# A change to a kernel

A Trainium2 kernel in raw Bass. Each change is traced through the code before it is run; then its result is given, and at the end why.

## The inputs

From the reference program:

~~~python
D_MODEL = 1024
BATCH = 1
SEQ = 512
DEPTH = 1
GRID_W = 64
CTX_LEN = 256
N_HEADS = 8
QK_NOPE_DIM = 64
QK_ROPE_DIM = 32
V_HEAD_DIM = 64
Q_LORA_RANK = 384
KV_LORA_RANK = 256
ROPE_THETA = 10000.0
CONV_DIM = 512
CONV_WIDTH = 3
D_FF = 2816
Q_BLOCK = 128
EPS = 1e-6
ATTN_DIM = N_HEADS * V_HEAD_DIM
KV_END = KV_LORA_RANK
KR_END = KV_END + QK_ROPE_DIM
Q_END = KR_END + Q_LORA_RANK
CX_END = Q_END + CONV_DIM
CB_END = CX_END + CONV_DIM
CC_END = CB_END + CONV_DIM
GA_END = CC_END + D_MODEL
GC_END = GA_END + D_MODEL
IN_COLS = GC_END
kernel_name = 'hybrid_mla_shortconv_convffn_dit_block'
_drawn_inputs = setup_inputs
def setup_inputs(seed: int = 0) -> dict:
    key = jax.random.key(seed)
    ks = jax.random.split(key, 24)
    L, D = DEPTH, D_MODEL
    def nrm(k, shape, fan_in, gain=1.0):
        return jax.random.normal(k, shape, jnp.float32) * (gain * fan_in ** -0.5)
    def norm_gain(k, shape):
        return 1.0 + 0.05 * jax.random.normal(k, shape, jnp.float32)
    def bias(k, shape):
        return 0.02 * jax.random.normal(k, shape, jnp.float32)
    return {
        'x': jax.random.normal(ks[0], (BATCH, SEQ, D), jnp.float32),
        'c': jax.random.normal(ks[1], (BATCH, D), jnp.float32),
        'ctx': jax.random.normal(ks[2], (BATCH, CTX_LEN, D), jnp.float32),
        'c_ctx': jax.random.normal(ks[3], (D,), jnp.float32),
        'w_ada': nrm(ks[4], (L, D, 6 * D), D, 0.5),
        'b_ada': bias(ks[5], (L, 6 * D)),
        'norm1_g': norm_gain(ks[6], (L, D)),
        'w_in': nrm(ks[7], (L, D, IN_COLS), D),
        'q_norm_g': norm_gain(ks[8], (L, Q_LORA_RANK)),
        'kv_norm_g': norm_gain(ks[9], (L, KV_LORA_RANK)),
        'w_uq': nrm(ks[10], (L, Q_LORA_RANK, N_HEADS * (QK_NOPE_DIM + QK_ROPE_DIM)), Q_LORA_RANK),
        'w_ukv': nrm(ks[11], (L, KV_LORA_RANK, N_HEADS * (QK_NOPE_DIM + V_HEAD_DIM)), KV_LORA_RANK),
        'conv_w': nrm(ks[12], (L, CONV_WIDTH, CONV_DIM), CONV_WIDTH),
        'conv_b': bias(ks[13], (L, CONV_DIM)),
        'w_attn_out': nrm(ks[14], (L, ATTN_DIM, D), ATTN_DIM),
        'w_conv_out': nrm(ks[15], (L, CONV_DIM, D), CONV_DIM),
        'w_o': nrm(ks[16], (L, D, D), D),
        'norm2_g': norm_gain(ks[17], (L, D)),
        'w_up': nrm(ks[18], (L, D, 2 * D_FF), D),
        'ffn_conv_w': nrm(ks[19], (L, CONV_WIDTH, 2 * D_FF), CONV_WIDTH),
        'ffn_conv_b': bias(ks[20], (L, 2 * D_FF)),
        'w_down': nrm(ks[21], (L, D_FF, D), D_FF),
        'final_g': norm_gain(ks[22], (D,)),
    }
def setup_inputs(seed=0):
    import zlib
    import numpy as np
    out = dict(_drawn_inputs(seed))
    spreads = {}
    factors = {'ctx': 8.0,
     'c_ctx': 4.159,
     'norm1_g': 3.045,
     'q_norm_g': 8.0,
     'kv_norm_g': 8.0,
     'w_uq': 4.16,
     'conv_b': 26.147,
     'norm2_g': 3.579,
     'ffn_conv_b': 8.0}
    for name, (base, spread) in spreads.items():
        noise = np.random.default_rng([zlib.crc32(name.encode()), seed]).standard_normal(out[name].shape)
        drawn = base * np.exp(spread * noise) if base else spread * noise
        out[name] = __import__('jax').numpy.asarray(drawn.astype(out[name].dtype))
    for name, factor in factors.items():
        out[name] = (out[name] * factor).astype(out[name].dtype)
    return out
~~~

## The kernel

This version passes the check below. Parts that the changes do not touch are left out, as marked.

~~~python
from contextlib import ExitStack
import numpy as np
import concourse.bass as bass
from concourse import mybir
F32 = mybir.dt.float32
F32R = mybir.dt.float32r
ACT = mybir.ActivationFunctionType
ALU = mybir.AluOpType
AX = mybir.AxisListType
P = 128
D = 1024
T = 512
C = 256
K = T + C
GRID_W = 64
HEADS = 8
NOPE, ROPE, VDIM = 64, 32, 64
QK = NOPE + ROPE
QR, KVR = 384, 256
CONV = 512
FF = 2816
# ... lines 22 to 31 left out
QT, KVT, CT, FT = QR // P, KVR // P, CONV // P, FF // P
TT, CTT, KT = T // P, C // P, K // P
SCALE = float(QK) ** -0.5
HALVES = ((0, T // 2), (T // 2, T))
SLOTS = 4
RAW = 2
# ... lines 38 to 41 left out
R_KVG = R_QG + QT
# ... lines 43 to 74 left out
def build(nc, x, c, ctx, c_ctx, w_ada, b_ada, norm1_g, w_in, q_norm_g, kv_norm_g, w_uq, w_ukv, conv_w,
# ... lines 76 to 78 left out
    with stack:
        def sem(name):
            return stack.enter_context(nc.semaphore(name))
        def sb(name, shape, dt=F32, scope=stack):
            return scope.enter_context(nc.sbuf_tensor(name, shape, dt))
# ... lines 84 to 88 left out
        work = sb("work", [P, 6, T])
        tab = sb("tab", [P, T])
# ... lines 91 to 106 left out
        chi = sb("chi", [P, DT, C], F32R, scope=early)
        clo = sb("clo", [P, DT, C], F32R, scope=early)
# ... lines 109 to 111 left out
        xnT = sb("xnT", [P, DT, K], scope=early)
# ... lines 113 to 124 left out
        cqhi = sb("cqhi", [P, QT, T], F32R, scope=cq)
        cqlo = sb("cqlo", [P, QT, T], F32R, scope=cq)
        krot = sb("krot", [P, K], scope=cq)
        krot2 = sb("krot2", [P, T], scope=cq)
        qtmp = sb("qtmp", [P, T], scope=cq)
        cx0 = sb("cx0", [P, T], scope=cq)
# ... lines 131 to 133 left out
        ckhi = sb("ckhi", [P, KVT, K], F32R, scope=att)
        cklo = sb("cklo", [P, KVT, K], F32R, scope=att)
        khi = sb("khi", [P, 2, K], F32R, scope=att)
        klo = sb("klo", [P, 2, K], F32R, scope=att)
        vs = sb("vs", [P, KT, HEADS, 2 * VDIM], F32R, scope=att)
        pr = ExitStack()
        ckraw = sb("ckraw", [P, KVT, K], scope=pr)
        pr.close()
        prob = sb("prob", [P, 2, K], scope=att)
# ... lines 143 to 172 left out
        ps = stack.enter_context(nc.psum_tensor("ps", [P, 8, BANK], F32))
        def wide(bank):
            return ps[:, bank:bank + 2, :].rearrange("p b n -> p (b n)")[:, 0:K]
# ... lines 176 to 190 left out
        S = {}
        def s(name):
            if name not in S:
                S[name] = sem(name)
            return S[name]
# ... lines 196 to 235 left out
        def headed_raw(slot, g):
            v = raw[:, slot % RAW, 0:g * QK].rearrange("p (g n) -> p g n", n=QK)
            r = v[:, :, NOPE:QK].rearrange("p g (a h j) -> p g a h j", a=2, h=2)
            return [v, r[:, :, :, 1, :], r[:, :, :, 0, :]]
        def headed(t, slot, g):
            v = t[:, slot, 0:g * P].rearrange("p (g n) -> p g n", n=P)
            r = v[:, :, QK:P].rearrange("p g (a h j) -> p g a h j", a=2, h=2)
            return [v[:, :, 0:QK], r[:, :, :, 0, :], r[:, :, :, 1, :]]
        def views(u, slot):
            if isinstance(u, int) and u in U_UQ:
                return headed_raw(slot, 2 * QT), headed(whi, slot, 2 * QT), headed(wlo, slot, 2 * QT)
# ... lines 247 to 258 left out
        def key_hi(act, u, slot):
            arrived(act, u, slot)
            wait(act, w_used, u - SLOTS + 1)
            for r, h in zip(headed_raw(slot, DT // 2), key_parts(key_tiles(whi, slot), NOPE)):
                if h.shape[-1] == ROPE:
                    r = r[:, :, NOPE:QK]
                ins = nc.scalar.activation(h, r, ACT.Copy)
            ins.then_inc(w_hi, 1)
            act.wait_ge(w_hi, u + 1)
            nc.scalar.activation(key_tiles(wlo, slot)[:, :, NOPE:P], key_tiles(whi, slot)[:, :, NOPE:P], ACT.Copy).then_inc(s("kr_both"), 1)
        def key_lo(pool, u, slot):
            wait(pool, w_used, u - SLOTS + 1)
            nc.gpsimd.memset(key_tiles(whi, slot)[:, :, 0:NOPE].bitcast(F32), 0.0).then_inc(s("kr_zero"), 1)
            pool.wait_ge(w_hi, u + 1)
            pool.wait_ge(s("kr_zero"), u - U_KR + 1)
            for r, h, l in zip(headed_raw(slot, DT // 2), key_parts(key_tiles(whi, slot), NOPE), key_parts(key_tiles(wlo, slot), 0)):
                if h.shape[-1] == ROPE:
                    r = r[:, :, NOPE:QK]
                ins = nc.gpsimd.tensor_tensor(out=l, in0=r, in1=h.bitcast(F32), op=ALU.subtract)
            ins.then_inc(w_lo, 1)
        def split_hi(act, u, slot, free=None):
            arrived(act, u, slot)
            wait(act, w_used, u - SLOTS + 1 if free is None else free)
            rv, hv, _ = views(u, slot)
            for n, (r, h) in enumerate(zip(rv, hv)):
                ins = nc.scalar.activation(h, r, ACT.Copy)
            ins.then_inc(w_hi, 1)
        def split_lo(e, u, slot, engine=None):
            e.wait_ge(w_hi, u + 1)
            rv, hv, lv = views(u, slot)
            for r, h, l in zip(rv, hv, lv):
                ins = (engine or nc.gpsimd).tensor_tensor(out=l, in0=r, in1=h.bitcast(F32), op=ALU.subtract)
            ins.then_inc(w_lo, 1)
        def used(e, u):
            e.wait_ge(w_used, u + 1)
        def query_ready(e, h):
            if h % 2 == 0:
                e.wait_ge(s("q_ps"), h // 2 + 1)
            else:
                used(e, U_UQ[h // 2])
        flat = work[:].rearrange("p a n -> p (a n)")
        sqk = [flat[:, m * K:(m + 1) * K] for m in range(2)]
        def qval(h):
            return (qtmp[:], work[:, 3, :])[h % 2]
        def probs(g):
            if g % 3 < 2:
                return prob[:, g % 3, :]
            return flat[:, 2 * T:2 * T + K]
        kraw = flat[:, 2 * T + K:2 * T + 2 * K]
        def exp_sum(g, n=1):
            return small[:, 18 + g % 8:18 + g % 8 + n]
        def inv_sum(g):
            return small[:, 8 + g % TT:9 + g % TT]
        k_rms, k_inv = small[:, 8:8 + KT], small[:, 18:18 + KT]
        q_rms = small[:, 4:4 + TT]
        q_scale = small[:, 26:26 + TT]
# ... lines 315 to 320 stand in the diff
            return (U_CX0, U_CC0)[n] if 3 * j + n < 2 else U_CONV + 3 * j + n - 2
        def latent_parts(k):
            return ((lkhi[:, k, :], lklo[:, k, :], raw[:, k % RAW, 0:KVR]),
                    (lqhi[:, k % 3, :], lqlo[:, k % 3, :], raw[:, k % RAW, KVR:KVR + QR]))
        def stream(n):
            return (n, 0, T, hhi, hlo, 0) if n < DT else (n - DT, T, K, chi, clo, 1)
        G = flat[:, 0:4 * P].rearrange("p (g n) -> p g n", n=P)
        rinv_rows = flat[:, 3 * T:4 * T]
        first_x, first_ctx = flat[:, 4 * T:5 * T], flat[:, 5 * T:6 * T]
        def first_part(k):
            return adaraw[:, k // 2, k % 2 * T:(k % 2 + 1) * T]
        def context_part(k):
            return parts[:, k, :]
        def tile_of(t, slot, k, n=P):
            return t[:, slot, k * n:(k + 1) * n]
        def mm3(pe, o, l, r, start, stop):
            pe.matmul(o, l[0], r[0], start=start, stop=False)
            pe.matmul(o, l[0], r[1], start=False, stop=False)
            return pe.matmul(o, l[1], r[0], start=False, stop=stop)
        def project(pe, o, slot, hi, lo, kt=DT, k0=0, start=True, stop=True):
            for k in range(kt):
                last = mm3(pe, o, (tile_of(whi, slot, k0 + k), tile_of(wlo, slot, k0 + k)),
                           (hi[:, k, :], lo[:, k, :]), start and k == 0, stop and k == kt - 1)
            return last
        def xn2(t):
            return flat[:, t % 3 * D:(t % 3 + 1) * D]
        def out_slot(k):
            return (whi[:, k, :], wlo[:, k, :]) if k < SLOTS else (ohi[:, k - SLOTS, :], olo[:, k - SLOTS, :])
        def h2_in(k):
            return ps[:, k // 4 * 2:k // 4 * 2 + 2, k % 4 * P:(k % 4 + 1) * P]
        def h2_v(k):
            return h2v[:, k, :].rearrange("p (t n) -> p t n", n=P)
        block = stack.enter_context(nc.Block())
        @block.sync
        def _(sp):
# ... lines 356 to 358 left out
            small_loads = [
                (0, R_N2 - 16, norm2_g.rearrange("(r n) -> r n", n=P), DT),
                (0, R_FG - 16, final_g.rearrange("(r n) -> r n", n=P), DT),
                (0, R_QG - 16, q_norm_g.rearrange("(r n) -> r n", n=P), QT),
# ... lines 363 to 405 left out
            sp.dma_start(tab[64:P, :], rope_tab).then_inc(s("tab_loaded"), 16)
            for n in range(2):
                u = U_KR + n
                kr = raw[:, u % RAW, 0:DT // 2 * QK].rearrange("p (k n) -> p k n", n=QK)
                load(sp, u, u % SLOTS, [(kr[:, k:k + 2, :], rows_of(w_in, 4 * n + k, 4 * n + k + 2, KR_END - QK, QK)) for k in (0, 2)])
            def query_load(m):
                slot = U_UQ[m] % SLOTS
                view = raw[:, slot % RAW, 0:2 * QT * QK].rearrange("p (k h n) -> p k h n", k=QT, n=QK)
                load(sp, U_UQ[m], slot, [(view[:, :, h, :], rows_of(w_uq, 0, QT, (2 * m + h) * QK, QK)) for h in (0, 1)])
# ... lines 415 to 423 left out
            ukv = w_ukv.rearrange("(k p) (h n) -> p k h n", p=P, n=NOPE + VDIM)
            slot = U_V % SLOTS
            load(sp, U_V, slot, [(raw[:, slot % RAW, k * 512:(k + 1) * 512].rearrange("p (h n) -> p h n", n=VDIM),
                                  ukv[:, k, :, NOPE:]) for k in range(KVT)])
            slot = U_N % SLOTS
            load(sp, U_N, slot, [(raw[:, slot % RAW, k * 512:(k + 1) * 512].rearrange("p (h n) -> p h n", n=NOPE),
                                  ukv[:, k, :, 0:NOPE]) for k in range(KVT)])
# ... lines 431 to 477 left out
        def _(pool):
# ... lines 479 to 490 left out
            def first_context_add(k):
                pool.wait_ge(s("ctx_part"), k + 1)
                wait(pool, s("first_ctx"), k - 1)
                nc.gpsimd.tensor_tensor(out=first_ctx, in0=context_part(0) if k == 1 else first_ctx, in1=context_part(k),
                                        op=ALU.add).then_inc(s("first_ctx"), 1)
# ... lines 496 to 508 left out
            for h in range(HEADS):
                pool.wait_ge(s("q_hi"), h + 1)
                nc.gpsimd.tensor_tensor(out=qlo[0:QK, h, :], in0=qval(h)[0:QK, :], in1=qhi[0:QK, h, :].bitcast(F32),
# ... lines 512 to 516 left out
            def keys_split(h):
                pool.wait_ge(s("k_raw"), h // 2 * 2 + 2)
                wait(pool, s("s_ps"), TT * (h - 1))
                src = kraw[h % 2 * NOPE:(h % 2 + 1) * NOPE, :]
                if h > 0:
                    nc.gpsimd.tensor_scalar(khi[0:NOPE, h % 2, :], src, 1.0, None, ALU.mult).then_inc(s("k_hi"), 1)
                if h % 2 == 0:
                    pool.wait_ge(s("k_hi"), h + 1)
                    nc.gpsimd.tensor_tensor(out=klo[0:NOPE, 0, :], in0=src, in1=khi[0:NOPE, 0, :].bitcast(F32),
# ... lines 526 to 581 left out
            for t in range(TT - 1):
                pool.wait_ge(s("y_scaled"), t + 1)
                nc.gpsimd.tensor_tensor(out=yo[:, t, :], in0=yo[:, t, :], in1=fgbc[:], op=ALU.mult).then_inc(s("y_gain"), 1)
            pool.wait_ge(s("x3_sum"), 2 * TT - 1)
            nc.gpsimd.tensor_tensor(out=yo[:, TT - 1, 0:512], in0=x2[:, TT - 1, 0:512], in1=fgbc[:, 0:512],
                                    op=ALU.mult).then_inc(s("y_part0"), 1)
        @block.scalar
        def _(act):
# ... lines 590 to 600 left out
            nc.scalar.activation(chl[:, :, 0:2], cvec[:], ACT.Copy).then_inc(s("chl_hi"), 1)
            nc.scalar.activation(small[:, 31:32], eps[:, 0:1], ACT.Sqrt)
            def upper_copy(t):
                act.wait_ge(s("xT_ps"), t + 1)
                nc.scalar.activation(xnT[:, 4:8, t * P:(t + 1) * P], ps[:, UPPER_BANK[t], :]
                                     .rearrange("p (k n) -> p k n", n=P), ACT.Copy).then_inc(s("xT_up"), 1)
# ... lines 607 to 614 left out
            def rinv_copy(t):
                act.wait_ge(s("rinv_ps"), t + 1)
                nc.scalar.activation(rinv_rows[:, t * P:(t + 1) * P], ps[:, 2, t * P:(t + 1) * P], ACT.Copy).then_inc(s("rinv_row"), 1)
            def ada_hi(u):
                split_hi(act, u, u % SLOTS)
            def mod_rows1(c_):
                used(act, 4 * c_ - 1)
                wait(act, s("cols1_ps"), c_ + 1)
                nc.scalar.activation(rows1[:], ps[0:4, 3, :], ACT.Copy).then_inc(s("rows1"), 1)
            def latent_hi(k):
                act.wait_ge(win_loaded[k % RAW], 32 * (k // RAW + 1))
                wait(act, s("win_used"), k - 2)
                for hi, lo, r in latent_parts(k):
                    ins = nc.scalar.activation(hi, r, ACT.Copy)
# ... lines 629 to 637 left out
            def context_scale(k):
                act.wait_ge(ada_loaded[k // 2], 32)
                nc.scalar.activation(context_part(k), first_part(k), ACT.Copy, scale=cvec[:, k, 1:2]).then_inc(s("ctx_part"), 1)
# ... lines 641 to 656 left out
            stream_hi(1)
            context_scale(6)
            context_scale(7)
            latent_hi(1)
            for c_ in range(1, CHUNKS):
                for u in range(4 * c_ - 4, 4 * c_):
                    ada_hi(u)
                mod_rows1(c_)
                for k in (2 * c_, 2 * c_ + 1):
                    latent_hi(k)
                    stream_hi(k)
                if c_ > 1:
                    upper_copy(TT + c_ - 2)
                if c_ < 3:
                    token_rms(TT + c_ - 1)
            for u in (U_KR, U_KR + 1):
                key_hi(act, u, u % SLOTS)
            def first_keys_raw(part):
                lo, hi = ((0, T), (T, K))[part]
                act.wait_ge(s("k_ps"), part + 1)
                nc.scalar.activation(kraw[:, lo:hi], ps[:, 6, 0:hi - lo], ACT.Copy).then_inc(s("k_raw"), 1)
            def keys_raw(pair):
                act.wait_ge(s("k_ps"), 2 * pair + 2)
                act.wait_ge(s("k_lo_even"), pair)
                act.wait_ge(s("k_lo_odd"), pair)
                nc.scalar.activation(kraw, wide(2 * (key_turn(pair) % 2)), ACT.Copy).then_inc(s("k_raw"), 2)
            for n in range(4):
                stream_hi(DT + n)
            for m in range(QT):
                act.wait_ge(s("lat_ps"), m + 1)
                nc.scalar.activation(work[:, 3 + m, :], ps[:, m, :], ACT.Square).then_inc(s("p_sq"), 1)
                nc.scalar.activation(cqhi[:, m, :], ps[:, m, :], ACT.Copy, scale=prm[:, R_QG + m:R_QG + m + 1]).then_inc(s("cq_hi"), 1)
                if m < 2:
                    stream_hi(DT + 4 + 2 * m)
                    stream_hi(DT + 5 + 2 * m)
            for u in U_UQ[0:2]:
# ... lines 693 to 699 stand in the diff
            for m in range(KVT):
                nc.scalar.activation(ckraw[:, m, :], wide(4 + 2 * m), ACT.Copy).then_inc(s("p_raw"), 1)
            split_hi(act, U_CX0, U_CX0 % SLOTS)
            def latent_rms():
                act.wait_ge(s("stat_ps"), 1)
                nc.scalar.activation(q_rms, ps[:, 6, 0:TT], ACT.Sqrt, bias=eps[:, 0:1], scale=1.0 / QR).then_inc(s("q_rms"), 1)
                nc.scalar.activation(k_rms, ps[:, 6, 8:8 + KT], ACT.Sqrt, bias=eps[:, 0:1], scale=1.0 / KVR).then_inc(s("k_rms"), 1)
                nc.scalar.activation(small[:, 31:32], eps[:, 0:1], ACT.Exp)
                split_hi(act, U_UQ[2], U_UQ[2] % SLOTS)
            def conv_x_copy(j):
                used(act, conv_unit(j, 0))
                wait(act, s("c_tap"), 2 * j)
                nc.scalar.activation(conv_x(j), ps[:, 7, :], ACT.Copy).then_inc(s("c_x"), 1)
            def conv_mid(j):
                act.wait_ge(s("c_prod"), j + 1)
                wait(act, s("z_lo"), j)
                nc.scalar.activation(conv_y, conv_x(j), ACT.Identity, bias=prm[:, R_CB + j:R_CB + j + 1],
                                     scale=prm[:, R_CW + CT + j:R_CW + CT + j + 1]).then_inc(s("c_mid"), 1)
            def conv_hi(j):
                act.wait_ge(s("c_z"), j + 1)
                act.wait_ge(s("s_ps"), TT * (2 * j + 2))
                nc.scalar.activation(qhi[:, 2 * j + 1, :], conv_y, ACT.Copy).then_inc(s("z_hi"), 1)
            for h in range(HEADS):
                query_ready(act, h)
                wait(act, s("q_lo"), h - 1)
                nc.scalar.activation(qval(h)[0:NOPE, :], ps[0:NOPE, QUERY_BANK[h % 3], :], ACT.Copy).then_inc(s("q_nope"), 1)
                act.wait_ge(s("q_rope"), 3 * h + 3)
                act.wait_ge(s("q_nope"), h + 1)
                nc.scalar.activation(qhi[0:QK, h, :], qval(h)[0:QK, :], ACT.Copy).then_inc(s("q_hi"), 1)
                if h == 0:
                    latent_rms()
                if h == 3:
                    conv_x_copy(0)
                if h in (1, 2, 4, 5):
                    u = {1: U_UQ[3], 2: U_CC0, 4: U_V, 5: U_N}[h]
                    split_hi(act, u, u % SLOTS)
                if 4 <= h < 4 + KVT:
                    act.wait_ge(s("ck_t"), h - 3)
                    nc.scalar.activation(ckhi[:, h - 4, :], ckraw[:, h - 4, :], ACT.Copy).then_inc(s("ck_hi"), 1)
            for n in range(2):
                split_hi(act, U_CONV + n, (U_CONV + n) % SLOTS)
            for kt in range(KT):
# ... lines 742 to 745 left out
                if kt == 3:
                    act.wait_ge(s("k_raw"), 2)
                    nc.scalar.activation(khi[0:NOPE, 0, :], kraw[0:NOPE, :], ACT.Copy).then_inc(s("k_hi"), 1)
# ... lines 749 to 755 left out
                nc.scalar.activation(vs[:, kt, :, 0:VDIM], ps[:, VALUE_BANK[kt], :].rearrange("p (h n) -> p h n", n=VDIM),
                                     ACT.Copy).then_inc(s("v_hi"), 1)
# ... lines 758 to 762 left out
            def output_part(h):
# ... lines 764 to 766 left out
                nc.scalar.activation(work[r, 0, :], ps[VDIM:P, 6, :], ACT.Copy).then_inc(s("o_part"), 1)
            def output_hi(h):
                r = slice((h % 2) * VDIM, (h % 2 + 1) * VDIM)
                act.wait_ge(s("o_val"), h + 1)
                nc.scalar.activation(qhi[r, h // 2 * 2, :], work[r, 0, :], ACT.Copy).then_inc(s("o_hi"), 1)
            exps(0)
            exps(1)
            for g in range(HEADS * TT):
# ... lines 775 to 779 left out
                nc.scalar.activation(pthi[:, 0:4, t * P:(t + 1) * P], ps[:, 4, :].rearrange("p (k n) -> p k n", n=P),
                                     ACT.Copy).then_inc(s("pt_hi"), 1)
                act.wait_ge(s("t_ps"), g + 1)
                nc.scalar.activation(pthi[:, 4:KT, t * P:(t + 1) * P], ps[:, 5, 0:K - 4 * P].rearrange("p (k n) -> p k n", n=P),
                                     ACT.Copy).then_inc(s("pt_hi"), 1)
# ... lines 785 to 802 left out
            for d in range(DT):
                b, w = 4 * (d % 2), 3 * (d % 2)
                for n in range(3):
# ... lines 806 to 813 left out
                    else:
                        act.wait_ge(s("m_sum"), d + 1)
                        nc.scalar.activation(mhi[:, d, :], work[:, w + 2, :], ACT.Copy).then_inc(s("m_hi"), 1)
# ... lines 817 to 831 left out
            def normed2(t):
                act.wait_ge(s("x2_rinv"), t + 1)
                nc.scalar.activation(xn2(t), x2[:, t, :], ACT.Copy, scale=small[:, 8 + t:9 + t]).then_inc(s("x2_xn"), 1)
            def h2_hi(n, i):
# ... lines 836 to 838 left out
                nc.scalar.activation(hhi[:, k, lo:hi], h2v[:, k, :], ACT.Copy).then_inc(s("h2_hi"), 1)
# ... lines 840 to 858 left out
            def up(i, first):
                for jj in range(2):
# ... lines 861 to 874 left out
                    nc.scalar.activation(at1(fhi, j), work[:, 3 * jj + 2, :], ACT.Copy).then_inc(s("f_hi"), 1)
# ... lines 876 to 884 left out
            for t in range(TT - 1):
# ... lines 886 to 893 left out
                nc.scalar.activation(yo[:, t, :], x2[:, t, :], ACT.Copy, scale=small[:, 8 + t:9 + t]).then_inc(s("y_scaled"), 1)
# ... lines 895 to 907 left out
            nc.scalar.activation(yo[:, t, 0:512], yo[:, t, 0:512], ACT.Copy, scale=small[:, 8 + t:9 + t]).then_inc(s("y_act"), 1)
        @block.vector
        def _(dve):
            dve.wait_ge(s("chl_hi"), 1)
            nc.vector.tensor_tensor(out=chl[:, :, 2:4], in0=cvec[:], in1=chl[:, :, 0:2].bitcast(F32), op=ALU.subtract).then_inc(s("chl_lo"), 1)
            nc.vector.tensor_tensor(out=sel[:], in0=ident[0:4, 0:2], in1=ident[0:4, 2:4], op=ALU.add).then_inc(s("chl_lo"), 1)
            def first_token(k):
                dve.wait_ge(ada_loaded[k // 2], 32)
                if k == 0:
                    nc.vector.tensor_scalar(ps[:, 3, :], first_part(k), cvec[:, k, 0:1], None, ALU.mult).then_inc(s("first_x"), 1)
                else:
                    dve.wait_ge(s("first_x"), k)
                    nc.vector.scalar_tensor_tensor(out=first_x if k == DT - 1 else ps[:, 3, :], in0=first_part(k),
                                                   scalar=cvec[:, k, 0:1], in1=ps[:, 3, :], op0=ALU.mult, op1=ALU.add).then_inc(s("first_x"), 1)
# ... lines 922 to 924 left out
            def token_scale(t, m, bank, done):
# ... lines 926 to 928 left out
                nc.vector.tensor_tensor(out=xnT[:, m:m + 4, t * P:(t + 1) * P], in0=ps[:, bank, :].rearrange("p (k n) -> p k n", n=P),
                                        in1=rows, op=ALU.mult).then_inc(s(done), 1)
# ... lines 931 to 934 left out
            def first_mods(j):
                dve.wait_ge(s("cols1_ps"), j + 1)
                nc.vector.tensor_scalar(shift[:, 0:1, j], ps[:, 3, j:j + 1], prm[:, R_BADA + j:R_BADA + j + 1], None,
                                        ALU.add).then_inc(s("mods1"), 1)
                nc.vector.tensor_scalar(gain[:, 0:1, j], ps[:, 3, 2 + j:3 + j], prm[:, R_N1 + j:R_N1 + j + 1],
                                        gain0[:, j:j + 1], ALU.mult, ALU.add).then_inc(s("mods1"), 1)
            def first_mods_context():
                dve.wait_ge(s("prm_ps"), 2)
                for j in range(2):
                    at = CTX_SUM_AT + j
                    nc.vector.tensor_scalar(shift[:, 1:2, j], ps[:, 7, at:at + 1], prm[:, R_BADA + j:R_BADA + j + 1], None,
                                            ALU.add).then_inc(s("mods1_ctx"), 1)
                    nc.vector.tensor_scalar(gain[:, 1:2, j], ps[:, 7, at + 2:at + 3], prm[:, R_N1 + j:R_N1 + j + 1],
                                            gain0[:, j:j + 1], ALU.mult, ALU.add).then_inc(s("mods1_ctx"), 1)
# ... lines 949 to 952 left out
            def token_norm(t):
# ... lines 954 to 956 left out
                nc.vector.tensor_scalar(xt[:, t % TT, :], xt[:, t % TT, :], small[:, 24 + t:25 + t], None, ALU.mult).then_inc(s("x_norm"), 1)
            def ada_lo(u):
                split_lo(dve, u, u % SLOTS, nc.vector)
            def mods1(c_):
                dve.wait_ge(s("cols1_ps"), c_ + 2)
                for j in range(2):
                    k = 2 * c_ + j
                    nc.vector.tensor_scalar(shift[:, :, k], ps[:, 3, 2 * j:2 * j + 2], prm[:, R_BADA + k:R_BADA + k + 1], None,
                                            ALU.add).then_inc(s("mods1"), 1)
                    nc.vector.tensor_scalar(gain[:, 0:2, k], ps[:, 3, 4 + 2 * j:6 + 2 * j], prm[:, R_N1 + k:R_N1 + k + 1],
                                            gain0[:, k:k + 1], ALU.mult, ALU.add).then_inc(s("mods1"), 1)
            def stream_value(n):
# ... lines 969 to 973 left out
                nc.vector.tensor_scalar(ht[:, n % 2, 0:hi - lo], xnT[:, k, lo:hi], gain[:, g, k:k + 1],
                                        shift[:, g, k:k + 1], ALU.mult, ALU.add).then_inc(s("h_t"), 1)
# ... lines 976 to 986 left out
            nc.vector.scalar_tensor_tensor(out=gain0[:], in0=prm[:, R_BADA + DT:R_BADA + 2 * DT], scalar=1.0, in1=prm[:, R_N1:R_N1 + DT],
                                           op0=ALU.add, op1=ALU.mult).then_inc(s("gain0"), 1)
# ... lines 989 to 1001 left out
            token_rinv(3)
            scale_up(1)
            scale_low(3)
            dve.wait_ge(s("gain0"), 1)
            for k in range(2):
                first_mods(k)
                stream_value(k)
                stream_lo(k)
            scale_up(2)
            scale_up(3)
            for c_ in range(1, CHUNKS):
                for u in range(4 * c_ - 4, 4 * c_):
                    ada_lo(u)
                if c_ == 2:
                    dve.wait_ge(s("prm_ps"), 2)
                    nc.vector.tensor_copy(prm[:, R_N2:R_END0], ps[:, 7, R_N2 - R_BADA:R_END0 - R_BADA]).then_inc(s("prm"), 1)
                    nc.vector.tensor_copy(prm[:, R_FW:R_END], ps[:, 7, R_FW:R_END]).then_inc(s("prm"), 1)
                    first_mods_context()
                mods1(c_)
                for k in (2 * c_, 2 * c_ + 1):
                    stream_value(k)
                    stream_lo(k)
                if c_ > 1:
                    lower_copy(TT + c_ - 2)
                if c_ < 3:
                    token_norm(TT + c_ - 1)
            for n in range(DT, 2 * DT):
                stream_value(n)
                stream_lo(n)
            for m in range(QT):
                dve.wait_ge(s("cq_hi"), m + 1)
                nc.vector.scalar_tensor_tensor(out=cqlo[:, m, :], in0=ps[:, m, :], scalar=prm[:, R_QG + m:R_QG + m + 1],
                                               in1=cqhi[:, m, :].bitcast(F32), op0=ALU.mult, op1=ALU.subtract).then_inc(s("cq_lo"), 1)
                if m >= 1:
                    dve.wait_ge(s("p_sq"), m + 1)
                    wait(dve, s("q_sum"), m - 1)
# ... lines 1038 to 1055 stand in the diff
                dve.wait_ge(s("kr"), 6 + 2 * b)
                nc.vector.tensor_tensor(out=klo[NOPE:QK, b, :], in0=kr, in1=khi[NOPE:QK, b, :].bitcast(F32),
                                        op=ALU.subtract).then_inc(s("kr"), 1)
            def value_lo(kt):
                dve.wait_ge(s("v_hi"), kt + 1)
                nc.vector.tensor_tensor(out=vs[:, kt, :, VDIM:], in0=ps[:, VALUE_BANK[kt], :].rearrange("p (h n) -> p h n", n=VDIM),
                                        in1=vs[:, kt, :, 0:VDIM].bitcast(F32), op=ALU.subtract).then_inc(s("v_lo"), 1)
            def keys_lo(h):
                dve.wait_ge(s("k_hi"), h + 1)
                nc.vector.tensor_tensor(out=klo[0:NOPE, 1, :], in0=kraw[NOPE:P, :], in1=khi[0:NOPE, 1, :].bitcast(F32),
                                        op=ALU.subtract).then_inc(s("k_lo_odd"), 1)
            for h in range(HEADS):
                r1, r2 = ps[NOPE:QK, QUERY_BANK[h % 3], :], work[NOPE:QK, 5, :]
                query_ready(dve, h)
                wait(dve, s("q_rope"), 3 * h)
                for n, (r, at) in enumerate(((r1, NOPE), (r2, QK))):
                    nc.vector.tensor_tensor(out=r, in0=ps[at:at + ROPE, QUERY_BANK[h % 3], :], in1=tab[at:at + ROPE, :],
                                            op=ALU.mult).then_inc(s("q_rope"), 1)
                dve.wait_ge(s("q_rope"), 3 * h + 2)
                wait(dve, s("q_lo"), h - 1)
                if h == 1:
                    dve.wait_ge(s("stat_ps"), 1)
                nc.vector.tensor_tensor(out=qval(h)[NOPE:QK, :], in0=r1, in1=r2, op=ALU.add).then_inc(s("q_rope"), 1)
                if h == 1:
                    dve.wait_ge(s("q_rms"), 1)
                    nc.vector.reciprocal(q_scale, q_rms).then_inc(s("q_rinv"), 1)
                    dve.wait_ge(s("k_rms"), 1)
# ... lines 1083 to 1090 stand in the diff
                    nc.vector.scalar_tensor_tensor(out=ckraw[:, m, :], in0=ckraw[:, m, :], scalar=prm[:, R_KVG + m:R_KVG + m + 1],
                                                   in1=wide(4), op0=ALU.mult, op1=ALU.mult).then_inc(s("ck_t"), 1)
                if h in (5, 6):
                    m = h - 5
                    dve.wait_ge(s("ck_hi"), m + 1)
                    nc.vector.tensor_tensor(out=cklo[:, m, :], in0=ckraw[:, m, :], in1=ckhi[:, m, :].bitcast(F32),
                                            op=ALU.subtract).then_inc(s("ck_lo"), 1)
            def conv_product(j):
                used(dve, conv_unit(j, 1))
                dve.wait_ge(s("c_x"), j + 1)
                nc.vector.tensor_tensor(out=conv_x(j), in0=ps[:, 7, :], in1=conv_x(j), op=ALU.mult).then_inc(s("c_prod"), 1)
            def conv_taps(j):
                dve.wait_ge(s("c_mid"), j + 1)
                nc.vector.scalar_tensor_tensor(out=conv_y[:, 1:T], in0=conv_x(j)[:, 0:T - 1], scalar=prm[:, R_CW + j:R_CW + j + 1],
                                               in1=conv_y[:, 1:T], op0=ALU.mult, op1=ALU.add).then_inc(s("c_tap"), 1)
                dve.wait_ge(s("c_tap"), 2 * j + 1)
                nc.vector.scalar_tensor_tensor(out=conv_y[:, 0:T - 1], in0=conv_x(j)[:, 1:T],
                                               scalar=prm[:, R_CW + 2 * CT + j:R_CW + 2 * CT + j + 1],
                                               in1=conv_y[:, 0:T - 1], op0=ALU.mult, op1=ALU.add).then_inc(s("c_tap"), 1)
            def conv_gate(j):
                dve.wait_ge(s("c_tap"), 2 * j + 2)
                used(dve, conv_unit(j, 2))
                nc.vector.tensor_tensor(out=conv_y, in0=ps[:, 7, :], in1=conv_y, op=ALU.mult).then_inc(s("c_z"), 1)
            conv_product(0)
            for kt in range(KT):
                value_lo(kt)
                if kt == 1:
                    conv_taps(0)
            def maxima(g):
                dve.wait_ge(s("s_ps"), g + 1)
                wait(dve, s("p_exp"), g - 3)
                top = ps[:, 2 * (turn(g) % 2) + 1, C:C + 1]
                nc.vector.reduce_max(top, wide(2 * (turn(g) % 2)), AX.X, negate=True).then_inc(s("nmax"), 1)
                dve.wait_ge(s("nmax"), g + 1)
                nc.vector.tensor_tensor(out=neg_bias(g), in0=top, in1=q_scale[:, g % TT:g % TT + 1], op=ALU.mult).then_inc(s("nbias"), 1)
            def normalize(g):
# ... lines 1127 to 1129 left out
                nc.vector.tensor_scalar(probs(g), probs(g), inv_sum(g), None, ALU.mult).then_inc(s("p_norm"), 1)
            def output_value(h):
                r = slice((h % 2) * VDIM, (h % 2 + 1) * VDIM)
                dve.wait_ge(s("o_part"), h + 1)
                nc.vector.tensor_tensor(out=work[r, 0, :], in0=ps[0:VDIM, 6, :], in1=work[r, 0, :], op=ALU.add).then_inc(s("o_val"), 1)
# ... lines 1135 to 1137 left out
            for g in range(HEADS * TT):
# ... lines 1139 to 1147 left out
                nc.vector.tensor_tensor(out=ptlo[:, 4:KT, t * P:(t + 1) * P],
                                        in0=ps[:, 5, 0:K - 4 * P].rearrange("p (k n) -> p k n", n=P),
# ... lines 1150 to 1161 left out
            def ada2_add(n):
                k, gg = n // 4, n % 4 * D
                dve.wait_ge(s(f"ada2_loaded{n % 3}"), 16 * (n // 3 + 1))
                if k == 0:
                    nc.vector.tensor_scalar(adacc[:, gg:gg + D], ada2[:, n % 3, :], cvec[:, k, 0:1], None, ALU.mult).then_inc(s("ada2_used"), 1)
                else:
                    dve.wait_ge(s("ada2_used"), n - 3)
                    nc.vector.scalar_tensor_tensor(out=adacc[:, gg:gg + D], in0=ada2[:, n % 3, :], scalar=cvec[:, k, 0:1],
                                                   in1=adacc[:, gg:gg + D], op0=ALU.mult, op1=ALU.add).then_inc(s("ada2_used"), 1)
            def gate_rows():
                dve.wait_ge(s("gbc_loaded"), 32)
                for n in range(4):
                    g = gbc[:, n // 2, n % 2 * 512:(n % 2 + 1) * 512]
                    dve.wait_ge(s("gbc_ps"), n + 1)
                    nc.vector.tensor_tensor(out=g, in0=ps[:, n, :], in1=g, op=ALU.add).then_inc(s("gbc_sum"), 1)
            for d in range(DT):
# ... lines 1178 to 1182 left out
                for n in range(2):
                    used(dve, U_MERGE + 3 * d + 2)
                    dve.wait_ge(s("g_sig"), 2 * d + n + 1)
                    nc.vector.tensor_tensor(out=work[:, w + n, :], in0=ps[:, b + 2 + n, :], in1=work[:, w + n, :],
                                            op=ALU.mult).then_inc(s("m_prod"), 1)
                dve.wait_ge(s("m_prod"), 2 * d + 2)
                wait(dve, s("m_lo"), d - 1)
                nc.vector.tensor_tensor(out=work[:, w + 2, :], in0=work[:, w, :], in1=work[:, w + 1, :],
                                        op=ALU.add).then_inc(s("m_sum"), 1)
# ... lines 1192 to 1195 left out
            nc.vector.tensor_tensor(out=mod[:, 3 * DT:5 * DT], in0=ps[:, 0, 0:2 * DT], in1=prm[:, R_BADA + 3 * DT:R_BADA + 5 * DT],
                                    op=ALU.add).then_inc(s("mods2"), 1)
            dve.wait_ge(s("mods2"), 1)
            nc.vector.scalar_tensor_tensor(out=gain[:, 2, :], in0=mod[:, 4 * DT:5 * DT], scalar=1.0, in1=prm[:, R_N2:R_N2 + DT],
                                           op0=ALU.add, op1=ALU.mult).then_inc(s("mods2"), 1)
            def residual(t, n):
# ... lines 1202 to 1206 left out
                nc.vector.tensor_tensor(out=ps[:, 2 * t + n, :], in0=ps[:, 2 * t + n, :], in1=gbc[:, 0, h], op=ALU.mult).then_inc(s("x2_mul"), 1)
                dve.wait_ge(s("x2_mul"), 2 * t + n + 1)
                nc.vector.tensor_tensor(out=x2[:, t, h], in0=ps[:, 2 * t + n, :], in1=x2[:, t, h], op=ALU.add).then_inc(s("x2_sum"), 1)
# ... lines 1210 to 1212 left out
            def h2_values(n, i):
# ... lines 1214 to 1218 left out
                nc.vector.tensor_scalar(h2_v(k), h2_in(k), gain[:, 2, k:k + 1], mod[:, 3 * DT + k:3 * DT + k + 1],
                                        ALU.mult, ALU.add).then_inc(s("h2_vd"), 1)
# ... lines 1221 to 1244 left out
            def up(i, first):
                for jj in range(2):
                    j = 2 * i + jj
                    for n in range(2):
                        u, p = work[:, 3 * jj + n, :], ps[:, (4 if first else 0) + 2 * jj + n, :]
                        dve.wait_ge(s("up_mid"), 2 * j + n + 1)
                        nc.vector.scalar_tensor_tensor(out=u[:, 1:T], in0=p[:, 0:T - 1], scalar=col(prm, R_FW + n * FT + j),
                                                       in1=u[:, 1:T], op0=ALU.mult, op1=ALU.add).then_inc(s("up_gate" if n == 0 else "up_val"), 1)
                        dve.wait_ge(s("up_gate" if n == 0 else "up_val"), 2 * j + 1)
                        nc.vector.scalar_tensor_tensor(out=u[:, 0:T - 1], in0=p[:, 1:T], scalar=col(prm, R_FW + 4 * FT + n * FT + j),
                                                       in1=u[:, 0:T - 1], op0=ALU.mult, op1=ALU.add).then_inc(s("up_gate" if n == 0 else "up_val"), 1)
# ... lines 1256 to 1259 left out
                    nc.vector.tensor_tensor(out=work[:, 3 * jj + 2, :], in0=work[:, 3 * jj, :], in1=work[:, 3 * jj + 1, :],
                                            op=ALU.mult).then_inc(s("f_prod"), 1)
# ... lines 1262 to 1267 left out
            def last_residual(t, n):
                h = slice(n * 512, (n + 1) * 512)
                dve.wait_ge(s("d_ps"), 2 * t + n + 1)
                nc.vector.tensor_tensor(out=ps[:, 2 * t + n, :], in0=ps[:, 2 * t + n, :], in1=gbc[:, 1, h], op=ALU.mult).then_inc(s("x3_mul"), 1)
                dve.wait_ge(s("x3_mul"), 2 * t + n + 1)
                nc.vector.tensor_tensor(out=x2[:, t, h], in0=ps[:, 2 * t + n, :], in1=x2[:, t, h], op=ALU.add).then_inc(s("x3_sum"), 1)
# ... lines 1274 to 1284 left out
            nc.vector.tensor_tensor(out=yo[:, t, h], in0=x2[:, t, h], in1=fgbc[:, h], op=ALU.mult).then_inc(s("y_part1"), 1)
# ... lines 1286 to 1288 left out
            nc.vector.tensor_scalar(yo[:, t, h], yo[:, t, h], small[:, 8 + t:9 + t], None, ALU.mult).then_inc(s("y_dve"), 1)
        @block.tensor
        def _(pe):
# ... lines 1292 to 1359 left out
            def latents(k, tiles):
                pe.wait_ge(s("win_lo"), k + 1)
                pe.wait_ge(s("h_lo"), k + 1)
                for m in tiles:
                    w = (tuple(t[:, k % 3, m * P:(m + 1) * P] for t in (lqhi, lqlo)) if m < QT else
                         tuple(t[:, k, (m - QT) * P:(m - QT + 1) * P] for t in (lkhi, lklo)))
# ... lines 1366 to 1368 left out
                    elif m == QT + KVT - 1:
# ... lines 1370 to 1382 left out
            every = range(QT + KVT)
# ... lines 1384 to 1413 left out
            for k in range(DT):
                u = U_KR + k // 4
                pe.wait_ge(s("h_lo"), DT + k + 1)
                for m in range(KVT):
                    last = mm3(pe, ps[:, 5 + 2 * m, 0:C], tuple(t[:, k, m * P:(m + 1) * P] for t in (lkhi, lklo)),
                               (chi[:, k, :], clo[:, k, :]), k == 0, k == DT - 1)
                    if k == DT - 1:
                        last.then_inc(s("lat_ps"), 1)
                last = key_pair(ps[:, 0, 0:C], u % SLOTS, k, chi, clo)
                if k % 4 == 3:
                    last.then_inc(w_used, 1)
            def latent_sums():
                pe.wait_ge(s("q_sum"), QT - 1)
                for t in range(TT):
                    pe.matmul(ps[:, 6, t:t + 1], work[:, 3, t * P:(t + 1) * P], ones[:, 0:1], start=True, stop=True)
                pe.wait_ge(s("k_ssq"), 1)
                for t in range(KT):
                    last = pe.matmul(ps[:, 6, 8 + t:9 + t], sqk[0][:, t * P:(t + 1) * P], ones[:, 0:1], start=True, stop=True)
                last.then_inc(s("stat_ps"), 1)
            def spread_inverse():
                pe.wait_ge(s("k_rinv"), 1)
                for t in range(KT):
                    last = pe.matmul(ps[:, 4 + t // TT, t % TT * P:(t % TT + 1) * P], k_inv[:, t:t + 1].to_broadcast([P, P]), ident[:],
                                     start=True, stop=True)
                last.then_inc(s("k_spread"), 1)
            def conv_piece(j, n, at, count):
                u = conv_unit(j, n)
                if at == 0:
                    unit(u)
                    if n > 0:
                        pe.wait_ge(s("c_x" if n == 1 else "c_prod"), j + 1)
                    elif j > 0:
                        pe.wait_ge(s("c_z"), j)
                for i in range(at, at + count):
                    k, term = i // 3, i % 3
                    last = pe.matmul(ps[:, 7, :], tile_of(wlo if term == 2 else whi, u % SLOTS, k),
                                     (hlo if term == 1 else hhi)[:, k, :], start=i == 0, stop=i == 3 * DT - 1)
                if at + count == 3 * DT:
                    last.then_inc(w_used, 1)
            pe.wait_ge(s("cq_lo"), QT)
# ... lines 1454 to 1460 stand in the diff
                for k in range(QT):
                    w = tuple(t[:, slot, (2 * k + h % 2) * P:(2 * k + h % 2 + 1) * P] for t in (whi, wlo))
                    last = mm3(pe, ps[:, QUERY_BANK[h % 3], :], w, (cqhi[:, k, :], cqlo[:, k, :]), k == 0, k == QT - 1)
                last.then_inc(s("q_ps") if h % 2 == 0 else w_used, 1)
                if h == 1:
                    pe.wait_ge(s("p_raw"), KVT)
                    latent_sums()
                if 1 <= h < 4:
                    conv_piece(0, 0, 8 * (h - 1), 8)
                if h == 2:
                    spread_inverse()
                if h >= 5:
                    conv_piece(0, 1, 8 * (h - 5), 8)
            def keys(pair, part):
                lo, hi = ((0, T), (T, K))[part]
                if pair == 0:
                    wait(pe, s("k_raw"), part)
                    o = ps[:, 6, 0:hi - lo]
                else:
                    o = ps[:, 2 * (key_turn(pair) % 2) + part, 0:hi - lo]
                    if part == 0:
                        turn_free(pe, key_turn(pair))
                for k in range(KVT):
                    w = tuple(t[:, k * 512 + pair * P:k * 512 + (pair + 1) * P] for t in (nhi, nlo))
                    last = mm3(pe, o, w, (ckhi[:, k, lo:hi], cklo[:, k, lo:hi]), k == 0, k == KVT - 1)
                last.then_inc(s("k_ps"), 1)
            pe.wait_ge(s("ck_lo"), KVT)
            pe.wait_ge(s("ck_t"), KVT)
            pe.wait_ge(s("kr"), 5)
            unit(U_V)
            def values(kt):
                slot = U_V % SLOTS
                wait(pe, s("v_lo"), kt - 3 if kt >= 4 else 0)
                for k in range(KVT):
                    last = mm3(pe, ps[:, VALUE_BANK[kt], :], (ckhi[:, k, kt * P:(kt + 1) * P], cklo[:, k, kt * P:(kt + 1) * P]),
                               (tile_of(whi, slot, k, 512), tile_of(wlo, slot, k, 512)), k == 0, k == KVT - 1)
# ... lines 1497 to 1510 left out
            def scores(g):
                h, t = g // TT, g % TT
                turn_free(pe, turn(g))
                if g == 0:
                    pe.wait_ge(s("q_lo"), HEADS)
                    pe.wait_ge(s("kr"), 9)
# ... lines 1517 to 1520 left out
                q = tuple(x_[0:QK, h, t * P:(t + 1) * P] for x_ in (qhi, qlo))
                for bank, lo, hi in ((1, T, K), (0, 0, T)):
                    last = mm3(pe, ps[:, 2 * (turn(g) % 2) + bank, 0:hi - lo], q,
                               (khi[0:QK, h % 2, lo:hi], klo[0:QK, h % 2, lo:hi]), True, True)
# ... lines 1525 to 1730 left out
~~~

## The check

Each version is built for the chip and then run in the instruction-level simulator with its race detector on. The run must end, and the outputs must be finite and agree with the reference within bounds. A version can fail by a data race, a semaphore race, a deadlock, NaN or inf, wrong values, a read of memory that it has not written, or a refusal by the build. The simulator fills memory that was never written with NaN and refuses most reads of bytes that still belong to an earlier tile.

## Change 1, to the kernel above

~~~diff
--- before.py
+++ after.py
@@ -315,6 +315,7 @@
         def neg_bias(g):
             return small[:, g % 4:g % 4 + 1]
         conv_y = tab[:]
+        kr_ctx = cx0[:, 0:C]
         def conv_x(j):
             return work[:, 1, :] if j else cx0[:]
         def conv_unit(j, n):
@@ -693,7 +694,7 @@
                 split_hi(act, u, u % SLOTS)
             used(act, U_KR + 1)
             nc.scalar.activation(krot2[NOPE:P, :], ps[0:NOPE, 3, :], ACT.Copy).then_inc(s("kr_low"), 1)
-            nc.scalar.activation(qtmp[NOPE:P, 0:C], ps[0:NOPE, 0, 0:C], ACT.Copy).then_inc(s("kr_low"), 1)
+            nc.scalar.activation(kr_ctx[NOPE:P, :], ps[0:NOPE, 0, 0:C], ACT.Copy).then_inc(s("kr_low"), 1)
             for m in range(KVT):
                 act.wait_ge(s("lat_ps"), QT + KVT + m + 1)
                 nc.scalar.activation(sqk[m], wide(4 + 2 * m), ACT.Square).then_inc(s("p_sq"), 1)
@@ -1038,18 +1039,18 @@
                     nc.vector.tensor_tensor(out=work[:, 3, :], in0=work[:, 3, :], in1=work[:, 3 + m, :], op=ALU.add).then_inc(s("q_sum"), 1)
             dve.wait_ge(s("p_sq"), QT + 2)
             nc.vector.tensor_tensor(out=sqk[0], in0=sqk[0], in1=sqk[1], op=ALU.add).then_inc(s("k_ssq"), 1)
+            kr, low = krot[NOPE:QK, :], krot2[NOPE:P, :]
             used(dve, U_KR + 1)
-            dve.wait_ge(s("tab_loaded"), 16)
             dve.wait_ge(s("kr_low"), 2)
-            kr, low = krot[NOPE:QK, :], krot2[NOPE:P, :]
-            kr_ps = ps[NOPE:P, 3, :]
-            nc.vector.tensor_tensor(out=kr_ps, in0=kr_ps, in1=low, op=ALU.add).then_inc(s("kr"), 1)
-            nc.vector.tensor_tensor(out=kr[:, T:K], in0=ps[NOPE:QK, 0, 0:C], in1=qtmp[NOPE:QK, 0:C], op=ALU.add).then_inc(s("kr"), 1)
-            dve.wait_ge(s("kr"), 2)
-            nc.vector.tensor_tensor(out=krot2[QK:P, :], in0=ps[QK:P, 3, :], in1=tab[QK:P, :], op=ALU.mult).then_inc(s("kr"), 1)
-            nc.vector.tensor_tensor(out=ps[NOPE:QK, 3, :], in0=ps[NOPE:QK, 3, :], in1=tab[NOPE:QK, :], op=ALU.mult).then_inc(s("kr"), 1)
-            dve.wait_ge(s("kr"), 4)
-            nc.vector.tensor_tensor(out=kr[:, 0:T], in0=ps[NOPE:QK, 3, :], in1=krot2[QK:P, :], op=ALU.add).then_inc(s("kr"), 1)
+            nc.vector.tensor_tensor(out=kr[:, T:K], in0=ps[NOPE:QK, 0, 0:C], in1=kr_ctx[NOPE:QK, :], op=ALU.add).then_inc(s("kr"), 1)
+            def rotary_key():
+                dve.wait_ge(s("tab_loaded"), 16)
+                nc.vector.tensor_tensor(out=ps[NOPE:P, 3, :], in0=ps[NOPE:P, 3, :], in1=low, op=ALU.add).then_inc(s("kr"), 1)
+                dve.wait_ge(s("kr"), 2)
+                nc.vector.tensor_tensor(out=krot2[QK:P, :], in0=ps[QK:P, 3, :], in1=tab[QK:P, :], op=ALU.mult).then_inc(s("kr"), 1)
+                nc.vector.tensor_tensor(out=ps[NOPE:QK, 3, :], in0=ps[NOPE:QK, 3, :], in1=tab[NOPE:QK, :], op=ALU.mult).then_inc(s("kr"), 1)
+                dve.wait_ge(s("kr"), 4)
+                nc.vector.tensor_tensor(out=kr[:, 0:T], in0=ps[NOPE:QK, 3, :], in1=krot2[QK:P, :], op=ALU.add).then_inc(s("kr"), 1)
             def rotary_key_split(b):
                 dve.wait_ge(s("kr"), 5)
                 nc.vector.tensor_copy(khi[NOPE:QK, b, :], kr).then_inc(s("kr"), 1)
@@ -1083,8 +1084,10 @@
                     nc.vector.reciprocal(k_inv, k_rms).then_inc(s("k_rinv"), 1)
                     dve.wait_ge(s("q_rinv"), 1)
                     nc.vector.tensor_scalar(q_scale, q_scale, SCALE, None, ALU.mult).then_inc(s("q_rinv"), 1)
-                if h in (1, 2):
-                    rotary_key_split(h - 1)
+                if h == 1:
+                    rotary_key()
+                if h in (2, 3):
+                    rotary_key_split(h - 2)
                 if 3 <= h < 3 + KVT:
                     m = h - 3
                     dve.wait_ge(s("k_spread"), 1)
@@ -1454,7 +1457,7 @@
             for h in range(HEADS):
                 unit(U_UQ[h // 2])
                 if h == 2:
-                    pe.wait_ge(s("kr"), 5)
+                    pe.wait_ge(s("kr"), 1)
                 wait(pe, s("q_rope"), 3 * (h - 2))
                 wait(pe, s("q_nope"), h - 2)
                 slot = U_UQ[h // 2] % SLOTS
~~~

### Trace

1. The hunks in order.
- Hunk 1 adds the name `kr_ctx = cx0[:, 0:C]`, a view of 256 columns of `cx0`.
- Hunk 2 (ACT) sends the copy of `ps[0:NOPE, 0, 0:C]` to `kr_ctx[NOPE:P, :]` instead of `qtmp[NOPE:P, 0:C]`. It still increments `kr_low`.
- Hunk 3 (DVE) leaves only the context add before the head loop. The bank 3 add, the two multiplies by `tab` and the final add go into `rotary_key()`, together with `dve.wait_ge(s("tab_loaded"), 16)`.
- Hunk 4 (DVE) calls `rotary_key()` at h=1. The splits move from h=1,2 to h=2,3.
- Hunk 5 (PE) relaxes the h=2 wait from `kr` 5 to `kr` 1.

2. Hunk 1 and 2: who writes `kr_ctx` before its read? ACT writes partitions 64..127, columns 0..255, and increments `kr_low` to 2. DVE waits `kr_low` 2 and reads partitions 64..95. Both start in SBUF partition 64, and the PSUM input has a 64-partition extent starting at 0. The write is F32 to SBUF. The first read is covered.

3. Does the later life of `cx0` overlap it? `conv_x(0)` is `cx0[:]`, written by ACT at h=3 in `conv_x_copy(0)`. That copy first waits `used(act, conv_unit(0, 0))`, whose last matmul is issued by PE in its h=3 trip, after PE's `kr` 1 wait at h=2. `kr` 1 is the increment on the add that reads `kr_ctx`. The overwrite is ordered. What `cx0`'s bytes held in an earlier scope rests on allocation lines left out. The ACT write follows `used(act, U_KR + 1)`, which comes after PE's last context matmul.

4. Does freeing `qtmp` hurt? `qval(0)` is `qtmp`, written by ACT on partitions 0..63 and by DVE on 64..95. Nothing of the key path is in it now, so no new overlap arises.

5. Counts of `kr`. Context add: 1. In `rotary_key`: the bank 3 add makes 2; wait 2; the multiplies make 3 and 4; wait 4; the last add makes 5. Split b=0 waits 5, copies (6), waits 6, subtracts (7). Split b=1 copies (8), waits `6 + 2*1 = 8`, subtracts (9). PE's `values` prelude waits 5 and `scores(0)` waits 9. All increments come from DVE in queue order, so no other engine's increment can satisfy a wait. The counts agree.

6. Can the later position deadlock? DVE reaches `rotary_key()` after the h=1 statistics, which need `stat_ps` (PE at h=1), `q_rms` and `k_rms` (ACT after its h=0). Of DVE's increments, PE at h=2 needs `kr` 1, issued by DVE before its loop, and in `spread_inverse()` `k_rinv` 1, issued at DVE h=1 before `rotary_key()`. PE at h=3 needs `q_rope` 3 and `q_nope` 1. PE at h=4 needs `q_rope` 6, issued at DVE h=1 before `rotary_key()`. ACT's h=1 needs `q_rope` 6 too. No cycle appears.

7. Bank 3 and the relaxed PE wait. `rotary_key` reads and writes `ps[64:128, 3, :]` while PE may be computing query 2. Is bank 3 one of the `QUERY_BANK` entries? The table's definition is left out. Value 1 of `kr` proves that bank 0's context columns were read; it proves nothing about `rotary_key`'s accesses to bank 3. If entry 2 is bank 0, the relaxed wait fits, since ACT's read of bank 0 also precedes `kr` 1 through `kr_low` 2. If it is bank 3, PE writes over the key product. The printed lines do not decide this, so no verdict rests on it. Other printed PE writes in this interval go to bank 6 (sums), 4 and 5 (spread), and 7 (conv), which do not touch bank 3.

8. The moved `tab_loaded` wait. Which instructions read `tab` on DVE, in order? The table comes from `sp.dma_start(tab[64:P, :], rope_tab).then_inc(s("tab_loaded"), 16)`. Before the change, DVE waited for it ahead of the key block, hence ahead of the whole head loop. After the change DVE runs: `kr_low` wait, context add, then head h=0.

9. Head h=0 on DVE: `query_ready(dve, 0)` waits `q_ps` 1, `wait(dve, s("q_rope"), 0)` asks for nothing, and then the loop over `(r1, NOPE), (r2, QK)` issues a multiply with `in1=tab[at:at + ROPE, :]`, at=64 and then at=96. Those are reads of `tab[64:96]` and `tab[96:128]`, exactly the bytes of the DMA. The only `tab_loaded` wait on DVE in the printed path now sits in `rotary_key()`, called at the end of the h=1 trip. Thus four multiplies (h=0 and h=1) read `tab` before the wait.

10. Does another wait order that DMA before h=0? `q_ps` 1 comes from PE, which waits `cq_lo` 3 and the U_UQ unit. `kr_low` 2 comes from ACT after `used(act, U_KR + 1)`. The chain reaches the `U_KR` and `U_UQ` weight loads, which SP issues after the table load. Issue order does not help: the Trainium skill's DMA page says that completion is not FIFO per issuing engine, and that two DMAs through one queue are ordered only by the completion semaphore. A later load's semaphore therefore says nothing about `tab`. No printed PE or ACT line waits on `tab_loaded`; several PE lines are left out, and none of the printed ones has cause to wait there.

11. Can the data be late in practice? The table load is issued well before the queries, so its bytes probably arrive first and the values would be right. The read still has no ordering against the write, which is what the race detector looks for. The later overwrite of `tab` as `conv_y` comes after the h=1 wait and is not disturbed.

12. Remaining operands. `rotary_key` holds the same instructions as before, with `low` and `krot2[QK:P]` unchanged, and each dependent pair keeps its `kr` wait (2, then 4). Moving the splits to h=2,3 leaves `khi[64:96]` and `klo[64:96]` complete before `kr` 9. ACT's later write to `khi` is on partitions 0..63. These places close.

13. Weighing. The certain fault on the printed lines is the read of `tab` at DVE h=0 and h=1 with the `tab_loaded` wait only behind them, met on every schedule as an unordered DMA write and engine read. The bank 3 question is open and would also be a conflict of accesses. The remaining doubt is an unseen wait that covers the table load, or a detector that takes same-queue DMAs as ordered. The forecast is a data race on `tab`.

Verdict before the run: it fails with a data race (chance of passing: 16 in 100).

### Result

The version failed with a data race.

~~~text
RaceCondition: Single-core race (core 0)
WRITE(work) without proper synchronization with prior op READ(work) which is DVE instruction #101, but this WRITE is only synchronized with DVE instructions through #100.
Prior Instruction I-2279 : DVE TensorTensor wait:S[q_sum]>=1 out=[dt.float32@work_set+1536:[[3072, 128], [1, 512]]] in=[dt.float32@work_set+1536:[[3072, 128], [1, 512]], dt.float32@work_set+2560:[[3072, 128], [1, 512]]] op=AluOpType.add  update:S[q_sum]++1
Current Instruction I-2287 : DVE TensorTensor out=[dt.float32@work_set+199168:[[3072, 32], [1, 512]]] in=[dt.float32@ps_set+393728:[[4096, 32], [1, 512]], dt.float32@tab_set+49152:[[512, 32], [1, 512]]] op=AluOpType.mult  update:S[q_rope]++1
~~~

## Trying a fix

No trace step found this fault. The WRITE starts at 199168 = 64·3072 + 2560: head 0's second multiply into `work[NOPE:QK, 5, :]`. The READ, DVE #101, is the `q_sum` add at m=2, reading `work[:, 5, :]` from 2560. The write is covered only through #100, likely the last `cqlo` subtract, known through PE's `cq_lo` wait and `q_ps`. Before, DVE's own `kr` waits for 2 and 4 covered #101; hunk 3 moved them into `rotary_key()`, after heads 0 and 1. A repair must wait on a DVE increment at or after #101 before the head loop. `kr` 1, on the context add, covers all three preceding adds and orders `kr` 2 after it. Steps 8 to 10's misplaced `tab_loaded` wait is the same slip, so it moves too.

~~~diff
--- before.py
+++ after.py
@@ -1044,6 +1044,7 @@
             dve.wait_ge(s("kr_low"), 2)
             nc.vector.tensor_tensor(out=kr[:, T:K], in0=ps[NOPE:QK, 0, 0:C], in1=kr_ctx[NOPE:QK, :], op=ALU.add).then_inc(s("kr"), 1)
+            dve.wait_ge(s("kr"), 1)
+            dve.wait_ge(s("tab_loaded"), 16)
             def rotary_key():
-                dve.wait_ge(s("tab_loaded"), 16)
                 nc.vector.tensor_tensor(out=ps[NOPE:P, 3, :], in0=ps[NOPE:P, 3, :], in1=low, op=ALU.add).then_inc(s("kr"), 1)
                 dve.wait_ge(s("kr"), 2)
~~~

Head 0 now starts after the context add completes, hence after the `q_sum` read, and after the table lands. Counts are unchanged: `kr` still reaches 9, and the new wait needs only an increment already issued by DVE, so no deadlock arises. The relaxed PE wait remains sound if `QUERY_BANK[2]` is bank 0; head 0 is shown in bank 1. A third entry of bank 3, or an unseen reuse of `cx0`, could still expose a second fault. Chance of passing: 81 in 100.

The patched version passed the check.

The pass bears out that the `kr` 1 wait cures the reported race. The moved `tab_loaded` wait was not tested alone, and no message named `tab`; it takes back that part of the change's delay. Not run on a chip. "A repair must wait on a DVE increment" is false: PE waits for `q_sum` 2 before giving `stat_ps`, so a wait for `stat_ps` would carry the order too. Nor must the wait stand before the head loop: any place ahead of head 0's second multiply serves.

## Why change 1 failed

The message shows the rule: for two compute instructions of the Vector engine, queue order does not count as ordering an earlier read before a later write, and a wait or an explicit drain has to carry the read's completion. The two self-waits on `kr` before the head loop had supplied it. On a chip the pair probably does no harm: three ops stand between. The Trainium skill's Vector engine page reports one intervening op removing stale reads after a same-engine write; its measurement is not of a read followed by a write.

The trace in hindsight. The outcome was reached by a wrong cause: step 9 decided it, on `tab`, and the message names `work`. Step 13's "The certain fault on the printed lines is the read of `tab`" is not borne out: the report came at head 0's second multiply, and the first, which reads `tab[64:96]`, drew none. Whether a left-out wait or the detector's view of DMA order covers those reads is not shown; the patched version waits before them, and the chip side stays open. Step 11's "The read still has no ordering against the write" is for the same reason not shown. Step 10's "A later load's semaphore therefore says nothing about `tab`" goes too far: by the Trainium skill's DMA page an increment lands after every earlier write of the engine that posts it, so a later load speaks for the engines that it runs on, and for no others. Step 12 checked only the pairs inside `rotary_key` and the splits; no step asked which earlier DVE ops the moved `kr` waits had covered. Step 7 rested on the left-out `QUERY_BANK`; the patched version keeps PE's relaxed `kr` 1 wait, and the checker raised no conflict there. The counts of steps 5 and 6 hold.

To carry over. When a block with waits on its own engine's semaphore is moved later, list every earlier op of that engine which those waits also covered, and check each of their buffers that is now accessed before those waits (here `work[:, 5, :]`), unless both accesses are reads or another wait carries the order.
